# A change to a kernel

A Trainium2 kernel in raw Bass. Each change is traced through the code before it is run; then its result is given, and at the end why.

## The inputs

From the reference program:

~~~python
D_MODEL = 1024
BATCH = 1
SEQ = 256
DEPTH = 1
GRID_W = 64
CTX_LEN = 256
DA_HEADS = 4
DA_HEAD_DIM = 64
DA_V_DIM = 2 * DA_HEAD_DIM
DA_WIDTH = DA_HEADS * DA_V_DIM
HG_HEADS = 4
HG_HEAD_DIM = 128
HG_WIDTH = HG_HEADS * HG_HEAD_DIM
MIX_WIDTH = DA_WIDTH + HG_WIDTH
IN_WIDTH = 3 * DA_WIDTH + 5 * HG_WIDTH
SPLITS = (DA_WIDTH, 2 * DA_WIDTH, 3 * DA_WIDTH, 3 * DA_WIDTH + HG_WIDTH,
          3 * DA_WIDTH + 2 * HG_WIDTH, 3 * DA_WIDTH + 3 * HG_WIDTH, 3 * DA_WIDTH + 4 * HG_WIDTH)
CTX_KV_END = 3 * DA_WIDTH + 3 * HG_WIDTH
CTX_SPLITS = (DA_WIDTH, 2 * DA_WIDTH, 2 * DA_WIDTH + HG_WIDTH, 2 * DA_WIDTH + 2 * HG_WIDTH)
CHUNK = 64
Q_BLOCK = 128
N_EXPERTS = 16
CAPACITY_FACTOR = 2
EXPERT_FF = 1024
ROPE_THETA = 10000.0
NORM_EPS = 1e-6
DEPTH_2 = 2
N_MIXERS = 2
MLA_HEADS = 8
QK_NOPE = 128
QK_ROPE = 64
V_DIM = 128
Q_LORA = 256
KV_LORA = 128
MLA_WIDTH = MLA_HEADS * V_DIM
MLA_IN_WIDTH = Q_LORA + KV_LORA + QK_ROPE + MLA_WIDTH
ROPE_AXIS_DIM = QK_ROPE // 2
def setup_inputs(seed=0):
    out = dict(first_inputs(seed))
    for name, value in second_inputs(seed + 1).items():
        if name != "x":
            out[name + "_2"] = value
    return out
def setup_inputs(seed=0):
    import zlib
    import numpy as np
    out = dict(_drawn_inputs(seed))
    spreads = {}
    factors = {'norm_post_ffn': 3.835,
     'da_lambda_k2': 3.493,
     'ctx_2': 5.718,
     'norm_g_2': 8.0,
     'b_ada_2': 4.955,
     'mla_g_qa_2': 8.0,
     'mla_w_qup_2': 2.975,
     'mla_g_kva_2': 8.0,
     'final_g_2': 2.882}
    for name, (base, spread) in spreads.items():
        noise = np.random.default_rng([zlib.crc32(name.encode()), seed]).standard_normal(out[name].shape)
        drawn = base * np.exp(spread * noise) if base else spread * noise
        out[name] = jnp.asarray(drawn.astype(out[name].dtype))
    for name, factor in factors.items():
        out[name] = (out[name] * factor).astype(out[name].dtype)
    return out
~~~

## The kernel

This version passes the check below. Parts that the changes do not touch are left out, as marked.

~~~python
from contextlib import ExitStack
import numpy as np
import concourse.bass as bass
from concourse import mybir
ALU = mybir.AluOpType
ACT = mybir.ActivationFunctionType
F32 = mybir.dt.float32
U8 = mybir.dt.uint8
AX = mybir.AxisListType.X
P = 128
D = 1024
J = D // P
T = 256
TB = T // P
TN = 512
HEADS = 4
DH = 64
E = 16
CAP = 2 * T // E
LAMBDA_INIT = 0.8 - 0.6 * float(np.exp(0.0))
EPS = 1e-6
LEVELS = [64, 32, 16, 8, 4, 2, 1]
MH = 8
NOPE, ROPE, QL, KVL = 128, 64, 256, 128
SLOTS = 6
LATE_SLOTS = 5
EARLY_SLOTS = 4
SLOT = J * TN
def f32_constants():
    s = np.arange(P)
    out, at = [], {}
    def put(name, a):
        a = np.asarray(a, np.float32).reshape(P, -1)
        at[name] = (sum(x.shape[1] for x in out), a.shape[1])
        out.append(a)
# ... lines 36 to 39 left out
    R = np.zeros((P, P))
# ... lines 41 to 51 left out
    put("cos", np.tile(np.cos(ang), (2, 1)))
    put("sin", np.tile(np.sin(ang), (2, 1)))
    put("sum_columns", (s % 32)[:, None] == np.arange(2)[None, :])
    put("rank", np.tile(np.arange(1, CAP + 1), (P, 1)))
    return np.concatenate(out, 1), at
def fourier_constants():
    t = np.arange(T)
    a = 2 * np.pi * ((t[:, None] * t[None, :]) % T) / T
    cs = np.concatenate([np.cos(a), np.sin(a)], 1) / np.sqrt(T)
    c = np.arange(P)
    b = 2 * np.pi * ((c[:, None] * c[None, :]) % P) / P
    return np.concatenate([cs[:P], cs[P:], np.cos(b) / np.sqrt(P), -np.sin(b) / np.sqrt(P)], 1).astype(np.float32)
def level_masks():
    s = np.arange(P)
    out = []
    for L in LEVELS:
        same = (s[:, None] // (2 * L)) == (s[None, :] // (2 * L))
        sh, rh = (s[:, None] // L) % 2, (s[None, :] // L) % 2
        out += [same & (sh == 0) & (rh == 1), same & (sh == 1) & (rh == 0)]
    out.append(np.eye(P, dtype=bool))
    return np.concatenate(out, 1).astype(np.float32)
CONST, CONST_AT = f32_constants()
N_CONST = CONST.shape[1]
N_MASK = (2 * len(LEVELS) + 1) * P
ROWS = {}
# ... lines 77 to 81 left out
N_ROWS = _n
N_BIAS = 2 * 6 * J
FIRST_MODS = [0, 1, 2, 3]
COLUMN_MODS = [6, 7, 8, 9, 12, 13, 14, 15, 18, 19, 20, 21]
GATE_MODS = [4, 5, 10, 11, 16, 17, 22, 23]
class Steps:
    def __init__(self, eng, own, reached):
        self.eng, self.own, self.reached, self.last = eng, own, reached, None
    def did(self, ins, sem=None):
        s = sem or self.own
        self.reached[s.name] = self.reached.get(s.name, 0) + 1
        ins.then_inc(s, 1)
        self.last = (s, self.reached[s.name])
    def settle(self):
        self.eng.wait_ge(*self.last)
def block_program(nc, a, out):
    ctx = ExitStack()
    with ctx:
        sems = {}
        def sem(name):
            if name not in sems:
                sems[name] = ctx.enter_context(nc.semaphore(name))
            return sems[name]
        def sb(name, n, parts=P, dt=F32):
            return ctx.enter_context(nc.sbuf_tensor(name, [parts, n], dt))
# ... lines 107 to 132 left out
        def C(name):
            o, n = CONST_AT[name]
            return const[:, o:o + n]
        ident = C("ident")
        bank = [ctx.enter_context(nc.psum_tensor(f"bank{b}", [P, TN], F32)) for b in range(8)]
# ... lines 138 to 142 left out
        def claim(name, b):
            turns[name] = (b, used[b])
            used[b] += 1
        def pe_take(pe, name):
            b, n = turns[name]
            if n:
                pe.wait_ge(freed[b], n)
            return bank[b]
        def wait_filled(eng, name):
            b, n = turns[name]
            eng.wait_ge(filled[b], n + 1)
            return bank[b]
        def wait_copied(eng, name):
            b, n = turns[name]
            eng.wait_ge(freed[b], n + 1)
        def fills(ins, name):
            ins.then_inc(filled[turns[name][0]], 1)
        def frees(steps, ins, name):
            b, n = turns[name]
            ins.then_inc(freed[b], 1)
            steps.last = (freed[b], n + 1)
        def wtile(w, n0, n=TN):
            return w[:, n0:n0 + n].rearrange("(j p) n -> p j n", p=P)
        w_in = a["w_in"][0]
        stream = []
        def tile(name, src):
            stream.append((name, src))
        def mod_tile(i):
            l, o = divmod((i - 12) * TN, 3 * D)
            tile(("ada", i), wtile(a["w_ada"][0], i * TN) if i < 12 else wtile(a["w_ada_2"][l], o))
# ... lines 173 to 204 left out
        def place(name, s):
            slot_of[name], turn_of[name] = s, slot_uses[s]
            slot_uses[s] += 1
# ... lines 208 to 214 left out
        def last_reader(name):
            kind = name[0]
            if kind == "ada":
                return ("mod", name[1])
            if kind == "in":
                return {3: ("zc", 0, TB - 1), 4: ("zc", 1, TB - 1), 6: ("hq", 1), 5: ("i", 2 * TB - 1),
                        1: ("k", HEADS - 1), 0: ("q", 1), 2: ("v", 2 * TB - 1), 7: ("g", TB - 1)}[name[1]]
            return {"out": ("y", TB - 1, name[-1]), "kvctx": ("kvc", TB - 1), "qup": ("qr", MH // 2 - 1),
                    "kvup": ("v2", 2 * TB - 1, 1), "mout": ("y2", TB - 1, name[-1]),
                    "fout": ("y3", TB - 1, name[-1]),
                    "min": {0: ("pa", TB - 1), 1: ("g2", 1), 2: ("g2", 3)}.get(name[-1]),
                    "fin": {0: ("fz", TB - 1, 0), 1: ("fz", TB - 1, 1), 2: ("fg", 1), 3: ("fg", 3)}.get(name[-1])}[kind]
        def slot_view(s, j, n):
            return ring[:, s * SLOT:s * SLOT + j * n].rearrange("p (j n) -> p j n", j=j)
        def wait_tile(pe, name, j=J, n=TN):
            s = slot_of[name]
            pe.wait_ge(landed[s], 16 * (turn_of[name] + 1))
            return slot_view(s, j, n)
# ... lines 233 to 238 left out
        QB_, QF_ = kd
        KFB = ictx
        XFB = ebuf[0]
# ... lines 242 to 271 left out
        MIX, MIXC, FFN, MLA, MLAC, FNO = range(6)
# ... lines 273 to 278 left out
        for i in FIRST_MODS:
            claim(("mod", i), i)
            claim(("modT", i), 4 + i)
        pb = [0]
        def pclaim(name):
            claim(name, pb[0] % 4)
            pb[0] += 1
        def claim_gate(d):
            for hp in range(2):
                pclaim(("z", d, hp))
            for b in range(TB):
                pclaim(("zc", d, b))
        def claim_mod(k):
            if k:
                pclaim(("modT", COLUMN_MODS[k - 1]))
            if k < len(COLUMN_MODS):
                pclaim(("mod", COLUMN_MODS[k]))
        claim_gate(0)
        claim_mod(0)
# ... lines 298 to 311 left out
        def claim_level(i, d):
            for g in range(2):
                claim(("lv", i, d, g), 4 + lb_turn[0] % 4)
                lb_turn[0] += 1
        def claim_levels(i):
            for d in range(2 if i < len(LEVELS) else 1):
                claim_level(i, d)
        claim_levels(0)
# ... lines 320 to 353 left out
        for s in range(2):
            for n in range(2):
                pclaim(("rot", s, n))
        context_work = [(), (("c2T", 0, 0),), (("c2T", 0, 1),), (("c2T", 1, 0),), (("c2T", 1, 1),),
                        (("kvc", 0),), (("kvc", 1),), (("kvcT",), ("kpcT",))]
        nq = 0
        for b in range(TB):
            for h in range(HEADS):
                for i in range(2):
                    claim(("s", b, h, i), nq % 4)
                    nq += 1
        nt = 0
        for b in range(TB):
            for h in range(HEADS):
                if h == 0:
                    claim(("o", b), 6 + b)
                claim(("aT", b, h), 4 + nt % 2)
                claim(("mod", GATE_MODS[nt]), 7 - b)
                claim(("gt", GATE_MODS[nt]), 7 - b)
                for name in context_work[nt]:
                    claim(name, 7 - b)
                nt += 1
        for b in range(TB):
            for g in range(2):
                claim(("mixT", b, g), 4 + (2 * b + g) % 4)
        for n in range(2):
            for b in range(TB):
                claim(("y", b, n), 2 * b + n)
        for b in range(TB):
            for g in range(2):
                claim(("x1T", b, g), 4 + (2 * b + g) % 4)
# ... lines 385 to 459 left out
        G = [hT[:, i * D:(i + 1) * D] for i in range(4)]
# ... lines 461 to 477 left out
        def weighted_of(part):
            e0, x = part
            return e0, x.rearrange("p (b e q c) -> p b e q c", b=TB, q=4, c=CAP)
# ... lines 481 to 514 left out
        def modr_of(i):
            if mod_turn[i] % 2:
                return modr1[:, :]
            return gates[:, 3072:3584] if i in GATE_MODS else vda[:, 3 * TN:4 * TN]
        block = ctx.enter_context(nc.Block())
        def expert_src(w, e, n):
            return w[bass.ds(e, 1), :, n * TN:(n + 1) * TN].rearrange("e (j p) n -> p (e j) n", p=P)
# ... lines 522 to 525 left out
        def _(sp):
# ... lines 527 to 533 left out
            for s in (4, 5, 0, 1, 2, 3):
                if s == EARLY_SLOTS:
                    sp.wait_ge(sem("scratch_done"), 1)
                if s == EARLY_SLOTS + 1:
                    wait_filled(sp, ("kvc", TB - 1))
                if s < EARLY_SLOTS:
                    wait_filled(sp, last_reader([n for n, _ in stream if slot_of[n] == s][-1]))
# ... lines 541 to 598 left out
        def _(pe):
            def sum_of(o, terms, start=True, stop=True):
                for i, (l, r) in enumerate(terms):
                    ins = pe.matmul(o, l, r, start=start and i == 0, stop=stop and i == len(terms) - 1)
                return ins
            def turn_chunks(name, src, g):
                o = pe_take(pe, name)
                for jj in range(4):
                    j = 4 * g + jj
                    ins = pe.transpose(o[:, jj * P:(jj + 1) * P], src[:, j * P:(j + 1) * P], ident)
                fills(ins, name)
            def mod_product(i):
                w = wait_tile(pe, ("ada", i))
                o = pe_take(pe, ("mod", i))
                for jj in range(2):
                    for q in range(4):
                        j = 2 * q + jj
                        ins = pe.matmul(o[32 * q:32 * q + 32, :], act_cols[i // 12][:, j, :], w[:, j, :],
                                        start=jj == 0, stop=jj == 1)
                fills(ins, ("mod", i))
            def mod_columns(i):
                wait_copied(pe, ("mod", i))
                o = pe_take(pe, ("modT", i))
                x = modr_of(i)
                for jj in range(4):
                    ins = pe.matmul(o[:, 2 * jj:2 * jj + 2], x[:, jj * P:(jj + 1) * P], C("sum_columns"),
                                    start=True, stop=True)
                fills(ins, ("modT", i))
            def mod_gate(i):
                wait_copied(pe, ("mod", i))
                o = pe_take(pe, ("gt", i))
                fills(pe.matmul(o[:, :], C("sum_columns")[:, 0:1].broadcast_to([P, P]), modr_of(i),
                                start=True, stop=True), ("gt", i))
            def mod_step(k):
                if k:
                    mod_columns(COLUMN_MODS[k - 1])
                if k < len(COLUMN_MODS):
                    mod_product(COLUMN_MODS[k])
# ... lines 637 to 654 left out
            def heads_out(name, w, hs, rhs, n):
                o = pe_take(pe, name)
                for i, h in enumerate(hs):
                    ins = sum_of(o[:, i * n:(i + 1) * n], [(w[:, j, h * P:(h + 1) * P], rhs[j]) for j in range(J)])
                fills(ins, name)
            def tokens_out(name, w, x, b, n=TN, n0=0):
                o = pe_take(pe, name)
                fills(sum_of(o[:, 0:n], [(x[:, j, b * P:(b + 1) * P], w[:, j, n0:n0 + n]) for j in range(J)]), name)
# ... lines 663 to 697 left out
            def level(i):
                for d in range(2 if i < len(LEVELS) else 1):
                    pe.wait_ge(sem("x_ready"), 2 * i + d + 1)
                    x = xbuf[(2 * i + d) % 3]
                    for g in range(2):
                        o = pe_take(pe, ("lv", i, d, g))
                        for k in range(4):
                            c = (4 * g + k) * P
                            r = x if i < len(LEVELS) else qh
                            ins = pe.matmul(o[:, k * P:(k + 1) * P], x[:, c:c + P], r[:, c:c + P],
                                            start=True, stop=True)
                        fills(ins, ("lv", i, d, g))
# ... lines 710 to 782 left out
            pe.wait_ge(sem("roped"), 1)
            def da_scores(b, h):
                for i in range(2):
                    o = pe_take(pe, ("s", b, h, i))
                    fills(pe.matmul(o[:, :], qz[i][:, h * T + b * P:h * T + (b + 1) * P], k3[:, h, :],
                                    start=True, stop=True), ("s", b, h, i))
            def context_product(kind, b=None, g=None):
                if kind == "c2T":
                    pe.wait_ge(sem("c2_normed"), b + 1)
                    turn_chunks(("c2T", b, g), c2[:, b, :], g)
                elif kind == "kvc":
                    w = wait_tile(pe, ("kvctx",), J, KVL + ROPE)
                    for g in range(2):
                        wait_copied(pe, ("c2T", b, g))
                    tokens_out(("kvc", b), w, uT, b, KVL + ROPE)
                else:
                    pe.wait_ge(sem("kvc_normed"), TB)
                    o = pe_take(pe, (kind,))
                    for b in range(TB):
                        src = kvn[:, b, 0:KVL] if kind == "kvcT" else kvn2[:, b, :]
                        ins = pe.transpose(o[:, b * P:(b + 1) * P], src, ident)
                    fills(ins, (kind,))
            da = [(b, h) for b in range(TB) for h in range(HEADS)]
            for b in range(2 * TB):
                wait_copied(pe, ("v", b))
            da_scores(*da[0])
            for n, (b, h) in enumerate(da):
                if n + 1 < len(da):
                    da_scores(*da[n + 1])
                mod_product(GATE_MODS[n])
                pe.wait_ge(sem("a_ready"), n + 1)
                o = pe_take(pe, ("aT", b, h))
                for k in range(4):
                    ins = pe.transpose(o[:, k * P:(k + 1) * P], pbuf[2 * (n % 2)][:, k * P:(k + 1) * P], ident)
                fills(ins, ("aT", b, h))
                wait_copied(pe, ("aT", b, h))
                o = pe_take(pe, ("o", b)) if h == 0 else bank[turns[("o", b)][0]]
                ins = sum_of(o[:, h * P:(h + 1) * P],
                             [(aTb[n % 2][:, k * P:(k + 1) * P], v3[:, k, h * P:(h + 1) * P]) for k in range(4)])
                if h == HEADS - 1:
                    fills(ins, ("o", b))
                mod_gate(GATE_MODS[n])
                for name in context_work[n]:
                    context_product(*name)
            for b in range(TB):
                pe.wait_ge(sem("mix_ready"), b + 1)
                for g in range(2):
                    turn_chunks(("mixT", b, g), mix[:, b, :], g)
            for b in range(TB):
                for g in range(2):
                    wait_copied(pe, ("mixT", b, g))
            for n in range(2):
                w = wait_tile(pe, ("out", n))
                for b in range(TB):
# ... lines 837 to 941 left out
            HW = NOPE + ROPE
# ... lines 943 to 978 left out
            for m in range(MH // 2):
                wait_copied(pe, ("qn", m))
            def mla_scores(h, b):
                if b == 0:
                    wait_copied(pe, ("kn", h))
                o = pe_take(pe, ("s2", h, b))
                fills(sum_of(o[:, :], [(qnT[:, h, b * P:(b + 1) * P], knT[:, h, :]),
                                       (qrz[:, h, b * P:(b + 1) * P], kp_all)]), ("s2", h, b))
            ml = [(h, b) for h in range(MH) for b in range(TB)]
            mla_scores(*ml[0])
            for b in range(2 * TB):
                for g in range(2):
                    wait_copied(pe, ("v2", b, g))
            for n, (h, b) in enumerate(ml):
                if n + 1 < len(ml):
                    mla_scores(*ml[n + 1])
                pe.wait_ge(sem("p2_ready"), n + 1)
                o = pe_take(pe, ("pT", h, b))
                for k in range(4):
                    ins = pe.transpose(o[:, k * P:(k + 1) * P], p2[n % 2][:, k * P:(k + 1) * P], ident)
                fills(ins, ("pT", h, b))
                if b == TB - 1:
                    wait_copied(pe, ("pT", h, 0))
                    wait_copied(pe, ("pT", h, 1))
                    o = pe_take(pe, ("o2", h))
                    fills(sum_of(o[:, 0:T], [(v2[:, k, h * P:(h + 1) * P], pTs[h % 2][:, k, :]) for k in range(4)]),
                          ("o2", h))
            for h in range(MH):
                wait_copied(pe, ("o2", h))
            for n in range(2):
                w = wait_tile(pe, ("mout", n))
# ... lines 1010 to 1048 left out
        def _(act):
            st = Steps(act, sem("act_step"), reached)
            def root_inverse(c0, n, width, signal, pairs=False):
                st.settle()
                if pairs:
                    for i in range(n):
                        st.did(act.activation(ssq[:, c0 + i:c0 + i + 1], ssq[:, c0 + 2 * i:c0 + 2 * i + 1],
                                              ACT.Identity, bias=ssq[:, c0 + 2 * i + 1:c0 + 2 * i + 2]))
                        st.settle()
                st.did(act.activation(lnb[:, c0:c0 + n], ssq[:, c0:c0 + n], ACT.Ln, bias=epsc, scale=1.0 / width))
                st.settle()
                st.did(act.activation(rr[:, c0:c0 + n], lnb[:, c0:c0 + n], ACT.Exp, scale=-0.5), sem(signal))
            def square(src, c, n=None):
                n = n or src.shape[1]
                st.did(act.activation(junk[:, 0:n], src, ACT.Square, accum_out=ssq[:, c:c + 1]))
                st.settle()
# ... lines 1065 to 1073 left out
            for s in range(2):
                for b in range(TB):
                    o = wait_filled(act, ("xT", s, b, 0))
                    frees(st, act.activation(hT3[:, 0:4, s * T + b * P:s * T + (b + 1) * P],
                                             o[:, :].rearrange("p (j t) -> p j t", j=4), ACT.Copy), ("xT", s, b, 0))
            def take_mod(i):
                k = mod_turn[i]
                if k >= 2:
                    p = mod_seq[k - 2]
                    wait_filled(act, ("gt" if p in GATE_MODS else "modT", p))
                o = wait_filled(act, ("mod", i))
                frees(st, act.activation(modr_of(i), o[:, :], ACT.Copy), ("mod", i))
            for i in FIRST_MODS:
                take_mod(i)
            act.wait_ge(sem("mc_ready"), 1)
            wait_copied(act, ("xT", 1, 1, 1))
# ... lines 1090 to 1101 left out
            for d in range(2):
# ... lines 1103 to 1106 left out
                for b in range(TB):
                    o = wait_filled(act, ("zc", d, b))
                    frees(st, act.activation(kc[d][:, b * TN:(b + 1) * TN], o[:, :], ACT.Exp, scale=-1.0),
                          ("zc", d, b))
                take_mod(COLUMN_MODS[d])
                act.wait_ge(sem("f_ready"), d + 1)
                st.did(act.activation(ebuf[d], kg[d], ACT.Ln), sem("lf_ready"))
                act.wait_ge(sem("fc_ready"), d + 1)
                st.did(act.activation(lfc[d], kc[d], ACT.Ln), sem("lfc_ready"))
            for hp in range(2):
                o = wait_filled(act, ("hq", hp))
                frees(st, act.activation(qh[:, hp * TN:(hp + 1) * TN], o[:, :], ACT.Copy), ("hq", hp))
            take_mod(COLUMN_MODS[2])
            for d in range(2):
                for b in range(TB):
                    o = wait_filled(act, ("dsum", d, b))
                    frees(st, act.activation(kd[d][:, b * TN:(b + 1) * TN], o[:, :], ACT.Exp), ("dsum", d, b))
            for b in range(2 * TB):
                o = wait_filled(act, ("i", b))
                dst = (ilat if b < TB else ictx)[:, (b % TB) * TN:(b % TB + 1) * TN]
                frees(st, act.activation(dst, o[:, :], ACT.Copy), ("i", b))
            take_mod(COLUMN_MODS[3])
            for d in range(2):
                o = wait_filled(act, ("S", d))
                frees(st, act.activation(state[:, d * TN:(d + 1) * TN], o[:, :], ACT.Copy), ("S", d))
            def decays(lo, hi):
                for k in range(lo, hi):
                    act.wait_ge(sem("distance"), k + 1)
                    st.did(act.activation(ebuf[k % 2], ebuf[k % 2], ACT.Exp), sem("decay"))
            def take_heads(tag, h):
                o = wait_filled(act, (tag, h))
                dst = k3[:, h, :] if tag == "k" else qT[:, h * TN:(h + 1) * TN]
                frees(st, act.activation(dst, o[:, :], ACT.Copy), (tag, h))
            decays(0, 4)
            take_mod(COLUMN_MODS[4])
            decays(4, 7)
            take_heads("k", 0)
            take_heads("k", 1)
            take_mod(COLUMN_MODS[5])
            take_heads("k", 2)
            take_heads("k", 3)
            decays(7, 8)
            take_mod(COLUMN_MODS[6])
            decays(8, 11)
            take_heads("q", 0)
            take_mod(COLUMN_MODS[7])
            take_heads("q", 1)
            decays(11, 12)
            take_mod(COLUMN_MODS[8])
            decays(12, 14)
            take_mod(COLUMN_MODS[9])
            st.did(act.activation(QF_.rearrange("p (h t) -> p h t", t=P), Bc[0][:, :, 1:P + 1], ACT.Exp))
            kb3 = Bc[1].rearrange("p (h b) t -> p h b t", b=TB)
# ... lines 1160 to 1166 left out
            st.did(act.activation(QB_, QB_, ACT.Exp), sem("end_decay"))
            take_mod(COLUMN_MODS[10])
            for b in range(2 * TB):
                o = wait_filled(act, ("v", b))
                frees(st, act.activation(v3[:, b, :], o[:, :], ACT.Copy), ("v", b))
                if b == 1:
                    take_mod(COLUMN_MODS[11])
            for d in range(2):
                o = wait_filled(act, ("cross", d))
# ... lines 1176 to 1182 left out
            for b in range(TB):
                o = wait_filled(act, ("g", b))
                st.did(act.activation(gb[:, b * TN:(b + 1) * TN], o[:, :], ACT.Exp, scale=-1.0), sem("gb_exp"))
            da = [(b, h) for b in range(TB) for h in range(HEADS)]
            def da_exp(n):
                b, h = da[n]
                if n >= 2:
                    wait_filled(act, ("aT",) + da[n - 2])
                for i in range(2):
                    act.wait_ge(sem("da_max"), 2 * n + i + 1)
                    o = bank[turns[("s", b, h, i)][0]]
                    c = (2 * n + i) % 4
                    frees(st, act.activation(pbuf[c], o[:, :], ACT.Exp, bias=mx[:, c:c + 1], scale=DH ** -0.5,
                                             accum_out=rs[:, c:c + 1]), ("s", b, h, i))
# ... lines 1197 to 1201 left out
            st.settle()
            def take_context(kind, b=None, g=None):
                if kind == "c2T":
                    o = wait_filled(act, ("c2T", b, g))
                    for jj in range(4):
                        j = 4 * g + jj
                        ins = act.activation(uT[:, j, b * P:(b + 1) * P], o[:, jj * P:(jj + 1) * P], ACT.Identity,
                                             bias=mc[:, MLAC, 0, j:j + 1], scale=mc[:, MLAC, 1, j:j + 1])
                        frees(st, ins, ("c2T", b, g)) if jj == 3 else st.did(ins)
                elif kind == "kvc":
                    o = wait_filled(act, ("kvc", b))
                    square(o[:, 0:KVL], b)
                    root_inverse(b, 1, KVL, "rstd_kvc")
                    st.settle()
            act.wait_ge(sem("scratch_done"), 1)
            da_exp(0)
            for n, (b, h) in enumerate(da):
                if n + 1 < len(da):
                    da_exp(n + 1)
                for name in (context_work[n - 1] if n else ()):
                    take_context(*name)
                take_mod(GATE_MODS[n])
                o = wait_filled(act, ("aT", b, h))
                frees(st, act.activation(aTb[n % 2], o[:, :], ACT.Copy), ("aT", b, h))
                if h == HEADS - 1:
                    o = wait_filled(act, ("o", b))
                    for i in range(HEADS):
                        square(o[:, i * P:(i + 1) * P], 4 * b + i)
                    root_inverse(4 * b, 4, P, "rstd_o")
                    st.settle()
            for b in range(TB):
                for g in range(2):
                    o = wait_filled(act, ("mixT", b, g))
                    frees(st, act.activation(mixT[:, 4 * g:4 * g + 4, b * P:(b + 1) * P],
                                             o[:, :].rearrange("p (j t) -> p j t", j=4), ACT.Copy), ("mixT", b, g))
            def branch_norm(tag, signal, before):
                if before is not None:
                    act.wait_ge(*before)
                for b in range(TB):
                    for n in range(2):
# ... lines 1242 to 1252 left out
            def residual_norm(k):
                for b in range(TB):
                    act.wait_ge(sem("x_updated"), TB * k + b + 1)
                    square(xr3[:, b, :], 4 + b)
                    root_inverse(4 + b, 1, D, "rstd_x")
                    st.settle()
            def turned_out(tag, dst):
                for b in range(TB):
                    for g in range(2):
                        o = wait_filled(act, (tag, b, g))
                        frees(st, act.activation(dst[:, 4 * g:4 * g + 4, b * P:(b + 1) * P],
                                                 o[:, :].rearrange("p (j t) -> p j t", j=4), ACT.Copy), (tag, b, g))
# ... lines 1265 to 1310 left out
            for m in range(MH // 2):
                o = wait_filled(act, ("g2", m))
                st.did(act.activation(tmpb[:, m * TN:(m + 1) * TN], o[:, :], ACT.Exp, scale=-1.0), sem("g2_exp"))
            ml = [(h, b) for h in range(MH) for b in range(TB)]
            def mla_exp(n):
                if n >= 2:
                    wait_filled(act, ("pT",) + ml[n - 2])
                act.wait_ge(sem("mla_max"), n + 1)
                frees(st, act.activation(p2[n % 2], bank[turns[("s2",) + ml[n]][0]][:, :], ACT.Exp,
                                         bias=mx[:, n % 2:n % 2 + 1], scale=(NOPE + ROPE) ** -0.5,
                                         accum_out=rs[:, n % 2:n % 2 + 1]), ("s2",) + ml[n])
            mla_exp(0)
            for n, (h, b) in enumerate(ml):
                if n + 1 < len(ml):
                    mla_exp(n + 1)
                o = wait_filled(act, ("pT", h, b))
                frees(st, act.activation(pTs[h % 2][:, :, b * P:(b + 1) * P],
                                         o[:, :].rearrange("p (k t) -> p k t", k=4), ACT.Copy), ("pT", h, b))
            residual_norm(2)
            turned_out("x3T", u2T)
            for b in range(TB):
                o = wait_filled(act, ("fz", b, 0))
                frees(st, act.activation(z3[:, b, 0:TN], o[:, :], ACT.Copy), ("fz", b, 0))
            for m in range(MH // 2):
                o = wait_filled(act, ("fg", m))
                st.did(act.activation(gates[:, m * TN:(m + 1) * TN], o[:, :], ACT.Exp, scale=-1.0), sem("fg_exp"))
            for g in range(8):
                o = wait_filled(act, ("fa", g))
# ... lines 1339 to 1341 left out
        def _(dve):
            st = Steps(dve, sem("dve_step"), reached)
            def step(ins, signal=None):
                st.did(ins, sem(signal) if signal else None)
            def sigmoid_in_place(x, steps=2):
                step(dve.tensor_scalar(x, x, 1.0, None, ALU.add))
                st.settle()
                step(dve.reciprocal(x, x))
                st.settle()
# ... lines 1351 to 1380 left out
            def mod_columns(i):
                sets = columns_of[i // 6 * 6]
                k, half = divmod(i % 6, 2)
                o = wait_filled(dve, ("modT", i))
                v = o[:, 0:8].rearrange("p (j r) -> p j r", r=2)
                for r, s in enumerate(sets):
                    c0 = (2 * s + k) * J + 4 * half
                    ins = dve.tensor_tensor(modc[:, c0:c0 + 4], v[:, :, r:r + 1].rearrange("p j r -> p (j r)"),
                                            biasc[:, 4 * i:4 * i + 4], ALU.add)
                    frees(st, ins, ("modT", i)) if r == len(sets) - 1 else step(ins)
            def fold(s, norm, signal):
                st.settle()
                step(dve.scalar_tensor_tensor(mc[:, s, 1, :], mc[:, s, 1, :], 1.0, norm, ALU.add, ALU.mult), signal)
                st.settle()
# ... lines 1395 to 1476 left out
            def halves(ap, L):
                return ap.rearrange("p (n x l) -> p n x l", x=2, l=L)
            def distance(k):
                i, d = divmod(k, 2)
                L = LEVELS[i]
                nb = P // (2 * L)
                e = ebuf[k % 2].rearrange("p (h n x l) -> p h n x l", h=2 * HEADS, x=2, l=L)
                shift = Bc[d][:, :, 1 - d:P + 1 - d].rearrange("p h (n x l) -> p h n x l", x=2, l=L)
                mid = Bc[d][:, :, 0:P].rearrange("p h (n x l) -> p h n x l", x=2, l=L)[:, :, :, 1, 0:1]\
                    .broadcast_to([P, 2 * HEADS, nb, L])
                step(dve.tensor_tensor(e[:, :, :, 0, :], mid, shift[:, :, :, 0, :], ALU.subtract))
                step(dve.tensor_tensor(e[:, :, :, 1, :], shift[:, :, :, 1, :], mid, ALU.subtract), "distance")
            def decayed(k):
                i, d = divmod(k, 2)
                L = LEVELS[i]
                dve.wait_ge(sem("decay"), k + 1)
                if k >= 3:
                    wait_filled(dve, ("lv", (k - 3) // 2, (k - 3) % 2, 1))
                x, e = halves(xbuf[k % 3], L), halves(ebuf[k % 2], L)
                kk, qq = halves(kg[d], L), halves(qh[:, :], L)
                first, second = (kk, qq) if d == 0 else (qq, kk)
                step(dve.tensor_tensor(x[:, :, 0, :], e[:, :, 0, :], first[:, :, 0, :], ALU.mult))
                step(dve.tensor_tensor(x[:, :, 1, :], e[:, :, 1, :], second[:, :, 1, :], ALU.mult), "x_ready")
                st.settle()
            def take(i, d, m):
                for g in range(2):
                    o = wait_filled(dve, ("lv", i, d, g))
                    st.settle()
                    mk = masks[:, m * P:(m + 1) * P].rearrange("p (a n) -> p a n", a=1).broadcast_to([P, 4, P])
                    frees(st, dve.copy_predicated(smat[:, g * TN:(g + 1) * TN].rearrange("p (a n) -> p a n", a=4),
                                                  mk, o[:, :].rearrange("p (a n) -> p a n", a=4)), ("lv", i, d, g))
            ng = colof("norm_g_2")
            def columns_before(i):
                ks = {0: (2,), 1: (3,), 2: (4,), 3: (5,), 4: (6,), 5: (7,), 6: (8,), 7: (9,)}[i]
                for k in ks:
                    mod_columns(COLUMN_MODS[k])
                if i == 1:
                    fold(FFN, colof("pre_ffn"), None)
                if i == 5:
                    fold(MLA, ng[:, 0:J], None)
                    fold(MLAC, ng[:, 0:J], None)
# ... lines 1518 to 1520 left out
            step(dve.memset(smat[:, :], 0.0))
            n_lv = 2 * len(LEVELS)
            distance(0)
            for k in range(n_lv):
# ... lines 1525 to 1533 left out
            take(*divmod(n_lv - 1, 2), n_lv - 1)
            columns_before(len(LEVELS))
            take(len(LEVELS), 0, n_lv)
            kf3 = Bc[0].rearrange("p (h b) t -> p h b t", b=TB)
            step(dve.tensor_tensor(KFB[:, 0:TN].rearrange("p (h t) -> p h t", t=P),
# ... lines 1539 to 1579 left out
            for s, (x, tag) in enumerate(((q3, "q"), (k3, "k"))):
# ... lines 1581 to 1594 left out
                else:
                    step(dve.tensor_tensor(x[:, :, 0:T], x[:, :, 0:T], r3, ALU.add), "roped")
            da = [(b, h) for b in range(TB) for h in range(HEADS)]
            def da_max(n):
                for i in range(2):
                    o = wait_filled(dve, ("s",) + da[n] + (i,))
                    c = (2 * n + i) % 4
                    step(dve.tensor_reduce(mx[:, 4 + c:5 + c], o[:, :], AX, ALU.max))
                    st.settle()
                    step(dve.tensor_scalar(mx[:, c:c + 1], mx[:, 4 + c:5 + c], -DH ** -0.5, None, ALU.mult), "da_max")
            def gate_rows(n):
                i, half = n // 2, n % 2
                o = wait_filled(dve, ("gt", GATE_MODS[n]))
                cs = slice(half * TN, (half + 1) * TN)
                frees(st, dve.tensor_tensor(G[i][:, cs], o[:, :], G[i][:, cs], ALU.add), ("gt", GATE_MODS[n]))
                if i < 2:
                    st.settle()
                    step(dve.tensor_tensor(G[i][:, cs], G[i][:, cs], post_norm[i][:, cs], ALU.mult))
            def take_context(kind, b=None):
                if kind == "kvc":
                    dve.wait_ge(sem("rstd_kvc"), b + 1)
                    o = bank[turns[("kvc", b)][0]]
                    step(dve.tensor_scalar(kvn[:, b, :], o[:, 0:KVL], rr[:, b:b + 1], None, ALU.mult))
                    frees(st, dve.tensor_copy(kvn2[:, b, :].rearrange("p (a n) -> p a n", a=2),
                                              o[:, KVL:KVL + ROPE].rearrange("p (a n) -> p a n", a=1)
                                              .broadcast_to([P, 2, ROPE])), ("kvc", b))
                    st.settle()
                    step(dve.memset(cf[:, 8:9], 0.0), "kvc_normed")
                elif kind == "kvcT":
                    o = wait_filled(dve, ("kvcT",))
                    frees(st, dve.tensor_scalar(ckv_ctx, o[:, 0:T], colof("g_kva"), None, ALU.mult), ("kvcT",))
                elif kind == "kpcT":
                    o = wait_filled(dve, ("kpcT",))
                    frees(st, dve.tensor_copy(kp_ctx, o[:, 0:T]), ("kpcT",))
            dve.wait_ge(sem("rstd_c2"), 1)
            for b in range(TB):
                step(dve.tensor_scalar(c2[:, b, :], c2[:, b, :], rr[:, b:b + 1], None, ALU.mult), "c2_normed")
            dve.wait_ge(sem("post_in"), 16 * 6)
            da_max(0)
            for n, (b, h) in enumerate(da):
                if n:
                    gate_rows(n - 1)
                if n + 1 < len(da):
                    da_max(n + 1)
                if n and context_work[n - 1] and context_work[n - 1][0][0] == "kvc":
                    take_context("kvc", context_work[n - 1][0][1])
                wait_copied(dve, ("s", b, h, 0))
                wait_copied(dve, ("s", b, h, 1))
                c = (2 * n) % 4
                step(dve.reciprocal(cf[:, c:c + 2], rs[:, c:c + 2]))
                st.settle()
                step(dve.tensor_tensor(cf[:, 4 + c:5 + c], cf[:, c + 1:c + 2], lamc, ALU.mult))
                st.settle()
                step(dve.tensor_scalar(pbuf[c + 1], pbuf[c + 1], cf[:, 4 + c:5 + c], None, ALU.mult))
                st.settle()
                step(dve.scalar_tensor_tensor(pbuf[c], pbuf[c], cf[:, c:c + 1], pbuf[c + 1], ALU.mult, ALU.add),
                     "a_ready")
                if h == HEADS - 1:
                    dve.wait_ge(sem("rstd_o"), b + 1)
                    o = bank[turns[("o", b)][0]]
                    for i in range(HEADS):
                        ins = dve.scalar_tensor_tensor(mix[:, b, i * P:(i + 1) * P], o[:, i * P:(i + 1) * P],
                                                       rr[:, 4 * b + i:4 * b + i + 1], subln[:, :], ALU.mult, ALU.mult)
                        frees(st, ins, ("o", b)) if i == HEADS - 1 else step(ins)
                    st.settle()
                    step(dve.memset(cf[:, 8:9], 0.0), "mix_ready")
            gate_rows(len(da) - 1)
            def affine(x, s, signal, n=T):
                for j in range(J):
                    step(dve.tensor_scalar(x[:, j, :], x[:, j, :], mc[:, s, 1, j:j + 1], mc[:, s, 0, j:j + 1],
                                           ALU.mult, ALU.add), signal if j == J - 1 else None)
            take_context("kvcT")
            take_context("kpcT")
            step(dve.memset(hidden_rows[64:P], 0.0))
            def add_branch(tag, i, k, norm):
# ... lines 1670 to 1683 left out
            def normalise(k, signal):
                for b in range(TB):
                    dve.wait_ge(sem("rstd_x"), TB * k + b + 1)
                    step(dve.tensor_scalar(xn[:, b, :], xr3[:, b, :], rr[:, 4 + b:5 + b], None, ALU.mult), signal)
            def turned_in(tag, x, s, signal):
                for b in range(TB):
                    for g in range(2):
                        wait_copied(dve, (tag, b, g))
                affine(x, s, signal)
# ... lines 1693 to 1798 left out
            def silu_bank(x, name):
                sigmoid_in_place(x)
                o = bank[turns[name][0]]
                frees(st, dve.tensor_tensor(x, x, o[:, :], ALU.mult), name)
            for m in range(MH // 2):
                dve.wait_ge(sem("g2_exp"), m + 1)
                silu_bank(tmpb[:, m * TN:(m + 1) * TN], ("g2", m))
            ml = [(h, b) for h in range(MH) for b in range(TB)]
            def mla_max(n):
                o = wait_filled(dve, ("s2",) + ml[n])
                c = n % 2
                step(dve.tensor_reduce(mx[:, 4 + c:5 + c], o[:, :], AX, ALU.max))
                st.settle()
                step(dve.tensor_scalar(mx[:, c:c + 1], mx[:, 4 + c:5 + c], -(NOPE + ROPE) ** -0.5, None, ALU.mult),
                     "mla_max")
            mla_max(0)
            for n, (h, b) in enumerate(ml):
                if n + 1 < len(ml):
                    mla_max(n + 1)
                wait_copied(dve, ("s2", h, b))
                c = n % 2
                step(dve.reciprocal(cf[:, c:c + 1], rs[:, c:c + 1]))
                st.settle()
                step(dve.tensor_scalar(p2[c], p2[c], cf[:, c:c + 1], None, ALU.mult), "p2_ready")
                if b == TB - 1 and h:
                    o = wait_filled(dve, ("o2", h - 1))
                    frees(st, dve.tensor_tensor(oT[:, h - 1, :], o[:, 0:T], gT[:, h - 1, :], ALU.mult),
                          ("o2", h - 1))
            o = wait_filled(dve, ("o2", MH - 1))
            frees(st, dve.tensor_tensor(oT[:, MH - 1, :], o[:, 0:T], gT[:, MH - 1, :], ALU.mult), ("o2", MH - 1))
            st.settle()
            add_branch("y2", 2, 2, 0)
            normalise(2, "x3_normed")
            turned_in("x3T", u2T, FNO, "u3_ready")
# ... lines 1833 to 1849 left out
_ROW_SOURCES = {"c": "c", "c_ctx": "c_ctx", "c_2": "c_2", "c_ctx_2": "c_ctx_2", "pre_mix": "norm_pre_mix",
                "pre_ffn": "norm_pre_ffn", "norm_g_2": "norm_g_2", "lower": "hg_lower_bound",
                "g_qa": "mla_g_qa_2", "g_kva": "mla_g_kva_2"}
_DIRECT = ["x", "ctx", "w_ada", "b_ada", "norm_post_mix", "norm_post_ffn", "w_in", "da_lambda_q1", "da_lambda_k1",
# ... lines 1854 to 1856 left out
def build(nc, arrays):
    a = {}
    for name, x in arrays.items():
        a[name] = nc.dram_tensor(name + "_dram", x.shape, mybir.dt.from_np(x.dtype), kind="ExternalInput").ap()
    out = nc.dram_tensor("out_dram", (1, T, D), F32, kind="ExternalOutput").ap()
    block_program(nc, a, out)
def laid_out(inputs):
    arrays = {n: np.ascontiguousarray(inputs[n]) for n in _DIRECT}
    arrays["rows"] = np.concatenate([np.asarray(inputs[_ROW_SOURCES[n]]).reshape(-1, P) for n in ROWS])
    arrays["bias_rows"] = np.concatenate([np.asarray(inputs[n]).reshape(-1, P) for n in ("b_ada", "b_ada_2")])
    arrays["const"], arrays["mask"], arrays["fft"] = CONST, level_masks(), fourier_constants()
    return arrays
def kernel(**inputs):
    import concourse.bacc as bacc
    from concourse.bass_utils import run_bass_kernel_spmd
    arrays = laid_out(inputs)
    nc = bacc.Bacc("TRN2", target_bir_lowering=False, num_devices=1)
    build(nc, arrays)
    r = run_bass_kernel_spmd(nc, [{n + "_dram": x for n, x in arrays.items()}], core_ids=[0])
    return r.results[0]["out_dram"]
~~~

## The check

Each version is built for the chip and then run in the instruction-level simulator with its race detector on. The run must end, and the outputs must be finite and agree with the reference within bounds. A version can fail by a data race, a semaphore race, a deadlock, NaN or inf, wrong values, a read of memory that it has not written, or a refusal by the build. The simulator fills memory that was never written with NaN and refuses most reads of bytes that still belong to an earlier tile.

## Change 1, to the kernel above

~~~diff
--- before.py
+++ after.py
@@ -362,17 +362,18 @@
                 for i in range(2):
                     claim(("s", b, h, i), nq % 4)
                     nq += 1
-        nt = 0
         for b in range(TB):
+            if b:
+                claim(("o", b), 7)
             for h in range(HEADS):
-                if h == 0:
-                    claim(("o", b), 6 + b)
-                claim(("aT", b, h), 4 + nt % 2)
-                claim(("mod", GATE_MODS[nt]), 7 - b)
-                claim(("gt", GATE_MODS[nt]), 7 - b)
-                for name in context_work[nt]:
-                    claim(name, 7 - b)
-                nt += 1
+                n = b * HEADS + h
+                claim(("aT", b, h), 4)
+                if n == 0:
+                    claim(("o", 0), 6)
+                for name in context_work[n]:
+                    claim(name, 4 if name == ("kpcT",) else 5)
+                claim(("mod", GATE_MODS[n]), 7 - b)
+                claim(("gt", GATE_MODS[n]), 7 - b)
         for b in range(TB):
             for g in range(2):
                 claim(("mixT", b, g), 4 + (2 * b + g) % 4)
@@ -806,24 +807,27 @@
             for b in range(2 * TB):
                 wait_copied(pe, ("v", b))
             da_scores(*da[0])
+            da_scores(*da[1])
             for n, (b, h) in enumerate(da):
-                if n + 1 < len(da):
-                    da_scores(*da[n + 1])
-                mod_product(GATE_MODS[n])
                 pe.wait_ge(sem("a_ready"), n + 1)
                 o = pe_take(pe, ("aT", b, h))
                 for k in range(4):
                     ins = pe.transpose(o[:, k * P:(k + 1) * P], pbuf[2 * (n % 2)][:, k * P:(k + 1) * P], ident)
                 fills(ins, ("aT", b, h))
+                if n + 2 < len(da):
+                    da_scores(*da[n + 2])
+                if n:
+                    mod_gate(GATE_MODS[n - 1])
                 wait_copied(pe, ("aT", b, h))
                 o = pe_take(pe, ("o", b)) if h == 0 else bank[turns[("o", b)][0]]
                 ins = sum_of(o[:, h * P:(h + 1) * P],
                              [(aTb[n % 2][:, k * P:(k + 1) * P], v3[:, k, h * P:(h + 1) * P]) for k in range(4)])
                 if h == HEADS - 1:
                     fills(ins, ("o", b))
-                mod_gate(GATE_MODS[n])
                 for name in context_work[n]:
                     context_product(*name)
+                mod_product(GATE_MODS[n])
+            mod_gate(GATE_MODS[-1])
             for b in range(TB):
                 pe.wait_ge(sem("mix_ready"), b + 1)
                 for g in range(2):
@@ -986,17 +990,18 @@
                                        (qrz[:, h, b * P:(b + 1) * P], kp_all)]), ("s2", h, b))
             ml = [(h, b) for h in range(MH) for b in range(TB)]
             mla_scores(*ml[0])
+            mla_scores(*ml[1])
             for b in range(2 * TB):
                 for g in range(2):
                     wait_copied(pe, ("v2", b, g))
             for n, (h, b) in enumerate(ml):
-                if n + 1 < len(ml):
-                    mla_scores(*ml[n + 1])
                 pe.wait_ge(sem("p2_ready"), n + 1)
                 o = pe_take(pe, ("pT", h, b))
                 for k in range(4):
                     ins = pe.transpose(o[:, k * P:(k + 1) * P], p2[n % 2][:, k * P:(k + 1) * P], ident)
                 fills(ins, ("pT", h, b))
+                if n + 2 < len(ml):
+                    mla_scores(*ml[n + 2])
                 if b == TB - 1:
                     wait_copied(pe, ("pT", h, 0))
                     wait_copied(pe, ("pT", h, 1))
@@ -1215,20 +1220,21 @@
                     st.settle()
             act.wait_ge(sem("scratch_done"), 1)
             da_exp(0)
+            da_exp(1)
             for n, (b, h) in enumerate(da):
-                if n + 1 < len(da):
-                    da_exp(n + 1)
-                for name in (context_work[n - 1] if n else ()):
-                    take_context(*name)
-                take_mod(GATE_MODS[n])
                 o = wait_filled(act, ("aT", b, h))
                 frees(st, act.activation(aTb[n % 2], o[:, :], ACT.Copy), ("aT", b, h))
+                if n + 2 < len(da):
+                    da_exp(n + 2)
                 if h == HEADS - 1:
                     o = wait_filled(act, ("o", b))
                     for i in range(HEADS):
                         square(o[:, i * P:(i + 1) * P], 4 * b + i)
                     root_inverse(4 * b, 4, P, "rstd_o")
                     st.settle()
+                for name in context_work[n]:
+                    take_context(*name)
+                take_mod(GATE_MODS[n])
             for b in range(TB):
                 for g in range(2):
                     o = wait_filled(act, ("mixT", b, g))
@@ -1320,12 +1326,13 @@
                                          bias=mx[:, n % 2:n % 2 + 1], scale=(NOPE + ROPE) ** -0.5,
                                          accum_out=rs[:, n % 2:n % 2 + 1]), ("s2",) + ml[n])
             mla_exp(0)
+            mla_exp(1)
             for n, (h, b) in enumerate(ml):
-                if n + 1 < len(ml):
-                    mla_exp(n + 1)
                 o = wait_filled(act, ("pT", h, b))
                 frees(st, act.activation(pTs[h % 2][:, :, b * P:(b + 1) * P],
                                          o[:, :].rearrange("p (k t) -> p k t", k=4), ACT.Copy), ("pT", h, b))
+                if n + 2 < len(ml):
+                    mla_exp(n + 2)
             residual_norm(2)
             turned_out("x3T", u2T)
             for b in range(TB):
@@ -1631,13 +1638,8 @@
                 step(dve.tensor_scalar(c2[:, b, :], c2[:, b, :], rr[:, b:b + 1], None, ALU.mult), "c2_normed")
             dve.wait_ge(sem("post_in"), 16 * 6)
             da_max(0)
+            da_max(1)
             for n, (b, h) in enumerate(da):
-                if n:
-                    gate_rows(n - 1)
-                if n + 1 < len(da):
-                    da_max(n + 1)
-                if n and context_work[n - 1] and context_work[n - 1][0][0] == "kvc":
-                    take_context("kvc", context_work[n - 1][0][1])
                 wait_copied(dve, ("s", b, h, 0))
                 wait_copied(dve, ("s", b, h, 1))
                 c = (2 * n) % 4
@@ -1649,6 +1651,12 @@
                 st.settle()
                 step(dve.scalar_tensor_tensor(pbuf[c], pbuf[c], cf[:, c:c + 1], pbuf[c + 1], ALU.mult, ALU.add),
                      "a_ready")
+                if n + 2 < len(da):
+                    da_max(n + 2)
+                if n:
+                    gate_rows(n - 1)
+                    if context_work[n - 1] and context_work[n - 1][0][0] == "kvc":
+                        take_context(*context_work[n - 1][0])
                 if h == HEADS - 1:
                     dve.wait_ge(sem("rstd_o"), b + 1)
                     o = bank[turns[("o", b)][0]]
@@ -1812,14 +1820,15 @@
                 step(dve.tensor_scalar(mx[:, c:c + 1], mx[:, 4 + c:5 + c], -(NOPE + ROPE) ** -0.5, None, ALU.mult),
                      "mla_max")
             mla_max(0)
+            mla_max(1)
             for n, (h, b) in enumerate(ml):
-                if n + 1 < len(ml):
-                    mla_max(n + 1)
                 wait_copied(dve, ("s2", h, b))
                 c = n % 2
                 step(dve.reciprocal(cf[:, c:c + 1], rs[:, c:c + 1]))
                 st.settle()
                 step(dve.tensor_scalar(p2[c], p2[c], cf[:, c:c + 1], None, ALU.mult), "p2_ready")
+                if n + 2 < len(ml):
+                    mla_max(n + 2)
                 if b == TB - 1 and h:
                     o = wait_filled(dve, ("o2", h - 1))
                     frees(st, dve.tensor_tensor(oT[:, h - 1, :], o[:, 0:T], gT[:, h - 1, :], ALU.mult),
~~~

### Trace

1. The diff in order.
 - Claims: `aT` moves to bank 4 always, `o(0)` stays on 6, `o(1)` stays on 7, context names go to 5 (`kpcT` to 4), and `mod`/`gt` stay on `7 - b`.
 - PE, attention: scores run two ahead, `mod_gate` lags one trip, `mod_product` goes last.
 - PE, MLA: scores two ahead after the transpose.
 - ACT, attention: exponentials two ahead, context and `take_mod` at the trip's end. ACT, MLA: two ahead.
 - DVE, attention: `da_max`, `gate_rows` and the `kvc` work follow `a_ready`. DVE, MLA: `mla_max` two ahead.
 - Touched: `pbuf`, `p2`, `mx`, `rs`, `cf`, `aTb`, `rr`, `modr`, banks 0 to 7, `filled` and `freed`.

2. Does PE take each bank in claim order? `pe_take` waits for `freed[b] >= n`, so a swap would break it.
 - Bank 4: aT0 to aT7, then kpcT, claimed after aT7 and taken in `context_work[7]` after the aT7 transposes.
 - Bank 5: c2T(0,0), c2T(0,1), c2T(1,0), c2T(1,1), kvc0, kvc1, kvcT in trips 1 to 7, as claimed.
 - Bank 7: mod G0 (end of trip 0), gt G0 (trip 1), and so on to mod G3 (end of trip 3), gt G3 (trip 4), then o1. `mod_gate(GATE_MODS[n - 1])` stands before `pe_take(pe, ("o", b))`, and the claim of o1 falls between trips 3 and 4.
 - Bank 6: o0, mod G4 (end of trip 4), gt G4 (trip 5), up to gt G7 after the loop.
 - mixT then takes 4, 5, 6, 7 after kpcT, kvcT, gt G7 and o1. The orders agree.

3. First trips: can the engines block each other?
 - PE issues s0 on banks 0,1 and s1 on 2,3. DVE publishes `da_max` 1 to 4. ACT runs exp0 and exp1.
 - DVE trip 0 waits for the s0 copies, raises `a_ready` to 1, then waits for s2. PE transposes aT0, then takes banks 0,1, freed by exp0, and fills s2.
 - ACT copies aT0 before `da_exp(2)`, so PE's `wait_copied(pe, ("aT", b, h))` needs no later PE work. PE sums o0 and fills mod G0; ACT takes it last.
 - In trip 1 PE needs `a_ready` 2, which DVE gives before `gate_rows(0)`. Scores s3 and gt G0 are issued before PE waits for the aT1 copy. No cycle appears.

4. Trips 3 and 4, where o changes bank.
 - DVE trip 3: `a_ready` 4, max of s5 (PE fills it after aT3), `gate_rows(2)`, whose gt G2 is filled by PE in trip 3 from mod G2, taken by ACT at the end of trip 2. Then `rstd_o` >= 1.
 - ACT trip 3: aT3 copy, exp5 (needs only DVE's max of s5), then squares of o0 once PE fills it. DVE frees bank 6.
 - PE ends trip 3 with mod G3 on bank 7 after `gate_rows(2)` frees gt G2. DVE does that before waiting for `rstd_o`.
 - PE trip 4: aT4, s6, gt G3, then o1 waits for the free of gt G3. DVE trip 4 does `a_ready` 5, max of s6, `gate_rows(3)`, each needing PE work already issued. This resolves.

5. Trips 5 to 7, the context chain.
 - kvc0 is filled in PE trip 5, squared and its inverse root taken by ACT in trip 5, and normalised and freed by DVE in trip 6 after `gate_rows(5)`. PE's kvc1 in trip 6 waits for that free, while gt G5 came earlier in PE's trip 6.
 - kvc1 is freed by DVE in trip 7 after `gate_rows(6)`. PE fills o1, then waits for `kvc_normed` >= 2, which DVE raises before its wait for `rstd_o` >= 2.
 - PE then fills kvcT, kpcT and mod G7. ACT's calls for kvcT and kpcT match neither branch and do nothing. ACT takes mod G7, PE fills gt G7, DVE runs `gate_rows(7)` and frees kvcT and kpcT, and mixT follows.

6. Is a `pbuf` or statistic overwritten early?
 - `da_exp(n+2)` writes the same `pbuf` pair and `rs` columns as n. It waits for aT(n) filled, which follows `a_ready` n+1, hence DVE's reads and PE's transpose.
 - `da_max(n+2)` reuses `mx` columns c. DVE has passed `wait_copied(dve, ("s", b, h, 1))`, so exp(n) has read them.
 - `aTb[n % 2]` is rewritten after aT(n) is filled. PE's o sum of n-2 stands before those transposes, and the Trainium skill says matmuls complete in program order.

7. Is `rr` or `modr` overwritten under a reader?
 - o0 uses `rr` 0 to 3, read by DVE in trip 3. ACT writes `rr` 0 for kvc0 in trip 5, after exp6, which needed DVE's max of s6 from trip 4. o1 uses columns 4 to 7, apart from kvc1's column 1.
 - `take_mod` of gate n waits for gt n-2 filled, which PE issues in trip n-1. The lagging gate reads the other `modr` buffer.
 - `cf[:, 8:9]` is rewritten after a settle on the later free of o, so the earlier memset has finished.

8. SP gates loads on `last_reader`, and kvc0 now precedes mod G5 on PE. Could the `kvctx` tile wait behind mod G5? The stream's order and slot assignment are left out. With four or five slots in use order its predecessor would be a far earlier tile, but this remains unseen. The gate for slot 5 still waits for kvc1 filled, PE's last read of `uT`; aliases of the scratch buffers are also left out.

9. MLA. Old PE order: s0, s1, pT0, s2, pT1, o2(0), s3, pT2. New: s0, s1, pT0, s2, pT1, s3, o2(0), pT2. Only score n+2 against o2 swaps. Their claims are left out (`late_claims`), so a shared bank cannot be excluded; the printed lines show no fault.
 - `mla_exp(n+2)` waits for pT(n) filled, protecting `p2` and `rs`. `mla_max(n+2)` follows `wait_copied(dve, ("s2", h, b))`, protecting `mx`.
 - PE issues score n+2 before the wait for the pT copy. ACT copies pT before `mla_exp(n+2)`. DVE's max of n+2 comes before it frees o2(h-1), and needs only a score issued ahead of o2(h). No cycle.
 - `pTs[h % 2]` is rewritten after pT(h,0), which PE issues after o2(h-2).

10. No new operand changes an instruction's engine or memory: ACT and DVE still read PSUM, and PE still writes it. Every name is claimed and freed once.

11. Weighing: no fault follows from the printed lines. The riskiest new access is o1 on bank 7 straight after the delayed gt G3, closed by the claim order and by `mod_gate(GATE_MODS[n - 1])` ahead of the take. What remains open is the unseen MLA claims and the stream order. The forecast is a pass.

Verdict before the run: it passes the check (chance of passing: 83 in 100).

### Result

The version passed the check.

## Why change 1 passed

A near version deadlocked:

~~~text
DeadlockException: Deadlock detected!
simulate(): machine quiescent with 20 timeline(s) still parked — deadlock:
  core 0 I-125: parked on SemWait { wait: SyncWait { sync_type: semaphore, id: 106, ant_name: Some("filled6"), wait_mode: sem_ge_imm, wait_value: Some(17), wait_reg: None }, receive_overhead_ns: 0 }
  core 0 I-1406: parked on SemWait { wait: SyncWait { sync_type: semaphore, id: 113, ant_name: Some("freed5"), wait_mode: sem_ge_imm, wait_value: Some(17), wait_reg: None }, receive_overhead_ns: 29 }
[cut]
~~~

From that version to this one:

~~~diff
--- before.py
+++ after.py
@@ -372,5 +372,5 @@
                     claim(("o", 0), 6)
                 for name in context_work[n]:
-                    claim(name, 5)
+                    claim(name, 4 if name == ("kpcT",) else 5)
                 claim(("mod", GATE_MODS[n]), 7 - b)
                 claim(("gt", GATE_MODS[n]), 7 - b)
~~~

The tightest place is PE's last trip. `context_work[7]` runs kvcT and kpcT, and only afterwards come `mod_product(GATE_MODS[7])` and the final `mod_gate(GATE_MODS[-1])`. DVE frees kvcT in `take_context("kvcT")`, which stands after `gate_rows(len(da) - 1)`, and that call waits for the same last gate on bank 6.

The near version claimed every context name on bank 5. PE's take of kpcT then needed kvcT freed, DVE needed the last gate filled, and PE could not reach it: a cycle. The message shows parked waits on `freed5` >= 17 and `filled6` >= 17. The first is likely PE at kpcT. The second waits for a fill of bank 6, and of the attention's fills there only the last `mod` and the last `gt` are still unissued. ACT and DVE would wait on these, but the low number I-125 points rather to SP, whose code stands before PE's and whose load gates wait on `filled` through `last_reader`. The message names no engines, and earlier claims on these banks are left out, so the 17s cannot be recounted.

`claim(name, 4 if name == ("kpcT",) else 5)` puts kpcT behind aT7 on bank 4. PE has already passed `wait_copied(pe, ("aT", b, h))` for aT7, so the take needs nothing from DVE.

The kernel before the change had kvcT and kpcT share bank 6, but there `mod_gate(GATE_MODS[n])` was issued before the context work, so DVE could proceed and free kvcT.

The deciding rule, from the code: `pe_take` waits until the bank's previous claim is freed. The wait on `freed5` in the message fits that cycle, and the one-line repair that passed removes it.

The trace in hindsight. The forecast was right. 

Steps 2 and 5 decided it. Step 2 put kpcT on bank 4 "claimed after aT7", and step 5 ran PE through kvcT, kpcT and mod G7 before `gate_rows(7)` and the frees. Neither says why kpcT needs no free of kvcT, and step 11 named o1 on bank 7 as the riskiest access instead, so the real danger was closed only implicitly.

Step 7 leans on the left-out `mod_seq`, step 8 on the left-out stream order and scratch aliases, and step 9 on the left-out MLA claims. The pass settles these doubts for the simulator's check; a chip run is not run.

To carry over. When an engine's work is reordered over shared PSUM banks, check for each take who frees the bank's previous claim, and whether that engine first waits for something the taking engine now issues later.
